# A change to a kernel

A Trainium2 kernel in raw Bass. Each change is traced through the code before it is run; then its result is given, and at the end why.

## The inputs

From the reference program:

~~~python
D_MODEL = 1024
BATCH = 1
SEQ = 256
DEPTH = 2
HEAD_DIM = 64
FOX_HEADS = 4
SB_HEADS = 4
MLA_HEADS = 4
MLA_Q_RANK = 256
MLA_KV_RANK = 128
MLA_NOPE_DIM = 64
MLA_ROPE_DIM = 32
MLA_V_DIM = 128
ROPE_THETA = 10000.0
BLOCK_Q = 128
FOX_W = FOX_HEADS * HEAD_DIM
SB_W = SB_HEADS * HEAD_DIM
MLA_W = MLA_HEADS * MLA_V_DIM
MIX_W = FOX_W + SB_W + MLA_W
IN_SPLITS = (FOX_W, FOX_W, FOX_W, FOX_HEADS, SB_W, SB_W, SB_W, MLA_Q_RANK, MLA_KV_RANK, MLA_ROPE_DIM)
IN_W = sum(IN_SPLITS)
PEER_HEADS = 8
PEER_NKEYS = 128
PEER_EXPERTS = PEER_NKEYS * PEER_NKEYS
PEER_QDIM = 128
PEER_TOPK = 16
TOKEN_CHUNK = 128
PLE_DIM = 256
EPS = 1e-6
kernel_name = "hymba_fox_stickbreak_mla_peer_trunk"
_drawn_inputs = setup_inputs
def setup_inputs(seed: int = 0) -> dict:
    key = jax.random.key(seed)
    ks = jax.random.split(key, 24)
    f32 = jnp.float32
    def normal(k, shape, scale):
        return jax.random.normal(k, shape, f32) * scale
    def gain(k, shape):
        return 1.0 + 0.02 * jax.random.normal(k, shape, f32)
    return {
        "x": normal(ks[0], (BATCH, SEQ, D_MODEL), 1.0),
        "p": normal(ks[1], (DEPTH, BATCH, SEQ, PLE_DIM), 1.0),
        "positions": jnp.broadcast_to(jnp.arange(SEQ, dtype=jnp.int32), (BATCH, SEQ)),
        "norm_mix_g": gain(ks[2], (DEPTH, D_MODEL)),
        "w_in": normal(ks[3], (DEPTH, D_MODEL, IN_W), D_MODEL ** -0.5),
        "b_forget": jax.random.uniform(ks[4], (DEPTH, FOX_HEADS), f32, 1.0, 5.0),
        "mla_q_norm_g": gain(ks[5], (DEPTH, MLA_Q_RANK)),
        "w_uq": normal(ks[6], (DEPTH, MLA_Q_RANK, MLA_HEADS * (MLA_NOPE_DIM + MLA_ROPE_DIM)), MLA_Q_RANK ** -0.5),
        "mla_kv_norm_g": gain(ks[7], (DEPTH, MLA_KV_RANK)),
        "w_ukv": normal(ks[8], (DEPTH, MLA_KV_RANK, MLA_HEADS * (MLA_NOPE_DIM + MLA_V_DIM)), MLA_KV_RANK ** -0.5),
        "mix_out_norm_g": gain(ks[9], (DEPTH, MIX_W)),
        "w_o": normal(ks[10], (DEPTH, MIX_W, D_MODEL), MIX_W ** -0.5),
        "norm_ffn_g": gain(ks[11], (DEPTH, D_MODEL)),
        "peer_w_query": normal(ks[12], (DEPTH, D_MODEL, PEER_HEADS * PEER_QDIM), D_MODEL ** -0.5),
        "peer_sub_keys": normal(ks[13], (DEPTH, PEER_HEADS, 2, PEER_NKEYS, PEER_QDIM // 2), (PEER_QDIM // 2) ** -0.5),
        "peer_u": normal(ks[14], (DEPTH, PEER_EXPERTS, D_MODEL), D_MODEL ** -0.5),
        "peer_v": normal(ks[15], (DEPTH, PEER_EXPERTS, D_MODEL), PEER_HEADS ** -0.5),
        "w_ple": normal(ks[16], (DEPTH, PLE_DIM, D_MODEL), PLE_DIM ** -0.5),
        "ple_norm_g": gain(ks[17], (DEPTH, D_MODEL)),
        "w_ple_gate": normal(ks[18], (DEPTH, D_MODEL, D_MODEL), D_MODEL ** -0.5),
        "final_norm_g": gain(ks[19], (D_MODEL,)),
    }
def setup_inputs(seed=0):
    import zlib
    import numpy as np
    out = dict(_drawn_inputs(seed))
    spreads = {}
    factors = {'mla_q_norm_g': 2.987, 'ple_norm_g': 24.427, 'final_norm_g': 8.086}
    for name, (base, spread) in spreads.items():
        noise = np.random.default_rng([zlib.crc32(name.encode()), seed]).standard_normal(out[name].shape)
        drawn = base * np.exp(spread * noise) if base else spread * noise
        out[name] = __import__('jax').numpy.asarray(drawn.astype(out[name].dtype))
    for name, factor in factors.items():
        out[name] = (out[name] * factor).astype(out[name].dtype)
    return out
~~~

## The kernel

This version passes the check below. Parts that the changes do not touch are left out, as marked.

~~~python
from contextlib import ExitStack
import numpy as np
import concourse.bass as bass
from concourse import mybir
ALU = mybir.AluOpType
ACT = mybir.ActivationFunctionType
AX_X = mybir.AxisListType.X
F32 = mybir.dt.float32
I32 = mybir.dt.int32
U32 = mybir.dt.uint32
P = 128
D = 1024
KT = D // P
SEQ, TILES, DEPTH = 256, 2, 2
STEPS = DEPTH * TILES
HEADS, HD = 4, 64
NOPE, ROPE, VD = 64, 32, 128
QK = NOPE + ROPE
QR, KVR = 256, 128
# ... lines 20 to 22 left out
PH, NKEY, TOPK = 8, 128, 16
# ... lines 24 to 31 left out
CANDIDATES = 4 * TOPK + (TOPK - 4) * 4
# ... lines 33 to 38 stand in the diff
HALF_P, HALF_D = P // 2, D // 2
# ... lines 40 to 45 left out
def layer_tile(s):
    return s // TILES, s % TILES
# ... lines 48 to 62 left out
HOPS = [2, 2, 2, 3, 3, 4, 4, 4, 3, 2.5, 2, 2, 1.5, 1.5]
# ... lines 64 to 73 stand in the diff
    return turns + [2, 2, 96]
def gate_heads(s, c):
    if s == 0:
        return slice(*CHUNKS[s][c])
    return slice(0, PH) if c == len(CHUNKS[s]) - 1 else None
# ... lines 79 to 85 stand in the diff
        total = PAIRS - TAIL if self.step == STEPS - 1 else PAIRS
        a, b = self.sent, round(total * sum(self.turns[:self.n]) / sum(self.turns))
        if self.n < len(self.turns):
            b = max(a, b - self.stream.behind)
        b = max(a, b)
# ... lines 91 to 116 stand in the diff
            if w >= 1:
                parts["front"](w + 1, turn)
# ... lines 119 to 130 left out
def trunk(nc, x, p_t, pos, gains, forget_b, ffn_g, final_g, w_in, w_latent, w_out, w_query, keys,
          rows, w_ple, w_gate, consts, out):
    with ExitStack() as ctx:
        def sb(name, shape, dt=F32):
            return ctx.enter_context(nc.sbuf_tensor(name, shape, dt))
        def sem(name):
            return ctx.enter_context(nc.semaphore(name))
# ... lines 138 to 142 left out
        xc = sb("xc", [P, 2, D])
        wa = sb("wa", [P, 2048])
# ... lines 145 to 148 left out
        row_gain = sb("row_gain", [P, D])
# ... lines 150 to 152 left out
        lifts = sb("lifts", [P, TILES, D])
# ... lines 154 to 157 left out
        qTf = sb("qTf", [P, HEADS, P])
        kTf = sb("kTf", [P, 2, SEQ])
        qTs = sb("qTs", [P, HEADS, P])
        kTs = sb("kTs", [P, 2, SEQ])
# ... lines 162 to 165 left out
        zf = sb("zf", [P, 3, HEADS])
        logf = sb("logf", [P, TILES, HEADS])
# ... lines 168 to 172 left out
        ssq = sb("ssq", [P, 3])
        inv = sb("inv", [P, 4, 3])
# ... lines 175 to 180 left out
        table_spare = sb("table_spare", [P, 1])
# ... lines 182 to 185 left out
        acc = ctx.enter_context(nc.psum_tensor("acc", [P, 2, 512], F32))
        bank = [ctx.enter_context(nc.psum_tensor(f"bank{i}", [P, 512], F32)) for i in range(6)]
        ident = cst[:, C_ID:C_ID + P]
# ... lines 189 to 202 left out
        lat = wa[:, 512:512 + QR + KVR]
        latT = wa[:, 0:3 * P].rearrange("p (k c) -> p k c", k=3)
        rot = wb[:, 0:(HEADS + 1) * ROPE].rearrange("p (h c) -> p h c", h=HEADS + 1)
        rot_p = wa[:, 1024:1024 + 4 * (HEADS + 1) * HALF].rearrange("p (i h c) -> p i h c", i=4, h=HEADS + 1)
        rotated = wa[:, 1600:1600 + (HEADS + 1) * ROPE].rearrange("p (h c) -> p h c", h=HEADS + 1)
        qf = wb[:, 1024:1024 + HEADS * QK].rearrange("p (h c) -> p h c", h=HEADS)
# ... lines 209 to 232 left out
        def query_place(g):
            b, col = ((2, 0), (3, 0), (2, 1), (3, 1), (2, 0))[g]
# ... lines 235 to 238 left out
        def work_slot(hd, s):
            return PH - 1 if (s, hd) == (0, 1) else hd
        def score(hp, s):
# ... lines 242 to 248 stand in the diff
        small_in = sem("small_in")
# ... lines 250 to 252 left out
        row_gain_in = sem("row_gain_in")
# ... lines 254 to 257 left out
        latent_done = sem("latent_done")
# ... lines 259 to 269 left out
        gate_ready = sem("gate_ready")
        dve_done = sem("dve_done")
        act_done = sem("act_done")
# ... lines 273 to 275 left out
        normed = sem("normed")
        turned = sem("turned")
        hT_ready = sem("hT_ready")
        projected = sem("projected")
        ahead_heads = sem("ahead_heads")
        cum_copied = sem("cum_copied")
        slab_in = [sem(f"slab_in{k}") for k in range(KT)]
        slab_used = sem("slab_used")
        latent_r = sem("latent_r")
        ple_r = sem("ple_r")
        heads_ready = sem("heads_ready")
        forget_in = sem("forget_in")
        forget_ln = sem("forget_ln")
        latents_left = sem("latents_left")
        logf_ready = sem("logf_ready")
        cum_ready = sem("cum_ready")
        latent_turned = sem("latent_turned")
        latT_ready = sem("latT_ready")
        latent_copied = sem("latent_copied")
        rotated_ready = sem("rotated_ready")
        full_turned = sem("full_turned")
        full_ready = sem("full_ready")
        scored = sem("scored")
# ... lines 299 to 309 left out
        group_in = sem("group_in")
        group_turned = sem("group_turned")
        group_hT = sem("group_hT")
        out_half = sem("out_half")
        query_half = sem("query_half")
        keys_half = sem("keys_half")
        query_ready = sem("query_ready")
        scores_read = sem("scores_read")
# ... lines 318 to 338 left out
        def leave_banks(s):
            return (bank[2], bank[3]) if s == 1 else (bank[0], bank[1])
        def out_banks(s):
            b = ((1, 3), (4, 0), (5, 2)) if s == 0 else ((2, 3), (4, 5), (0, 1))
            return [([bank[i] for i in pair], slab) for pair, slab in zip(b, (0, 1, 3))]
        order = weight_order()
        block = ctx.enter_context(nc.Block())
# ... lines 346 to 352 stand in the diff
                seen[s.name] = seen.get(s.name, 0) + n
                eng.wait_ge(s, seen[s.name])
            return next_of
        @block.sync
        def _(sp):
# ... lines 358 to 450 left out
        def _(pe):
# ... lines 452 to 460 left out
            def experts(step, k):
                n = step * PAIRS + k
                j = n % RING
                pe.wait_ge(diag_ready, n + 1)
                if step == STEPS - 1 and k >= WHOLE:
                    r = (k - WHOLE) // TAIL
                    for c in range(2):
                        last = pe.matmul(acc[rows_of(c), r, :], diag[:, j, :], ring[:, j, D:][:, cols_of(c)],
                                         start=False, stop=True, skip_group_check=True)
                    last.then_inc(row_used, 1)
                    return
                for r, c in TILES_PE:
                    last = pe.matmul(acc[rows_of(c), r, :], diag[rows_of(r), j, :], ring[rows_of(r), j, D:][:, cols_of(c)],
                                     start=False, stop=True, skip_group_check=True)
                last.then_inc(row_used, 1)
            def begin(w):
                if w >= 1:
# ... lines 478 to 484 stand in the diff
            def turn_half(src, half):
                for k in range(half * KT // 2, (half + 1) * KT // 2):
                    last = pe.transpose(bank[half][:, k % 4 * P:k % 4 * P + P], src[:, k * P:(k + 1) * P], ident)
                last.then_inc(turned, 1)
# ... lines 489 to 557 left out
            def ahead():
                n = ahead_turn[0]
                ahead_turn[0] += 1
# ... lines 561 to 582 stand in the diff
                    pe.matmul(cum[:, 0:HEADS], ones, logf[:, 0, :], start=False, stop=True)
                last = pe.matmul(cum[0:HEADS, P:2 * P], logf[:, t, :], tri_le, start=True, stop=(t == 0))
# ... lines 585 to 597 stand in the diff
                    next_of(held_in[HELD - 1], 16)
                w = held[:, HELD - 1, :] if kept else weights()
                g = min(k, 2)
                first, stop = k <= 2, k != 2
                for c in range(2):
                    for a in range(2):
                        last = pe.matmul(out_banks(s)[g][0][c][:, :], hT[:, 2 * k + a, :],
                                         w[:, a * D + c * 512:a * D + c * 512 + 512],
# ... lines 606 to 616 stand in the diff
                        next_of(held_in[k], 16)
                    for a in range(2):
                        for i, hd in enumerate(heads):
                            last = pe.matmul(query_place(g)[:, i * P:(i + 1) * P],
# ... lines 621 to 631 stand in the diff
                        last = pe.matmul(score(hp, 0), queryT[b:b + 64, query_slot(hd, 0), :],
                                         held_keys[b:b + 64, hd * P:(hd + 1) * P], start=True, stop=True)
                last.then_inc(keys_half, 1)
# ... lines 635 to 665 stand in the diff
                        last = pe.matmul(bank[kt][:, pair * 2 * P:(pair + 1) * 2 * P], kTs[:, pair, kt * P:(kt + 1) * P],
                                         qTs[:, 2 * pair:2 * pair + 2, :], start=True, stop=True)
                last.then_inc(stick_scored, 1)
# ... lines 669 to 674 stand in the diff
                weigh(s, bank[4], probsT, lambda kt, hd: vf[:, kt, hd * HD:(hd + 1) * HD], HD)
# ... lines 676 to 698 left out
                if s == 0:
# ... lines 700 to 714 stand in the diff
# ... lines 715 to 723 left out
                if s == 0:
                    query_group(0)
                    next_of(held_keys_in, 16)
# ... lines 727 to 734 stand in the diff
# ... lines 735 to 761 left out
            def products(l, t, w, b):
# ... lines 763 to 766 left out
# ... lines 767 to 789 stand in the diff
            def lift(s):
# ... lines 791 to 883 left out
        def _(act):
            next_of = waiter(act)
            def experts(step, k):
                n = step * PAIRS + k
                j = n % RING
                act.wait_ge(dotted, n + 1)
                act.activation(gel[:, j:j + 1], pre[:, j:j + 1], ACT.Gelu).then_inc(gelued, 1)
                act.wait_ge(gelued, n + 1)
                g = gate[:, step % 2, k:k + 1]
                if step == STEPS - 1 and k >= WHOLE:
                    act.wait_ge(gate_tail_ready, 4)
                    g = gate_tail[:, k - WHOLE:k - WHOLE + 1]
                act.activation(act_w[:, j:j + 1], g, ACT.Copy,
                               scale=gel[:, j:j + 1]).then_inc(weighted, 1)
                act.wait_ge(weighted, n + 1)
                act.activation(diag[:, j, :], block_id, ACT.Copy, scale=act_w[:, j:j + 1]).then_inc(diag_ready, 1)
            class GatedStream(Stream):
                def __call__(self, step, a, b):
                    if b > a:
                        act.wait_ge(gate_ready, len(CHUNKS[0]) + step if step else min(c + 1 for c, part in enumerate(CHUNKS[0]) if part[1] * TOPK >= b))
                    Stream.__call__(self, step, a, b)
            def exps(s, src, slot, scale):
                l, t = layer_tile(s)
                next_of(peak_ready)
                for hd in range(HEADS):
                    act.activation(src[:, hd, 0:(t + 1) * P], src[:, hd, 0:(t + 1) * P], ACT.Exp,
                                   bias=peak[:, slot, hd:hd + 1], scale=scale,
                                   accum_out=den[:, slot, hd:hd + 1]).then_inc(probs_ready, 1)
            def copy_probsT(s):
                l, t = layer_tile(s)
# ... lines 914 to 923 stand in the diff
                        r = slice(half * HD, (half + 1) * HD)
                        act.activation(pairs[r, :, half, :], q2[r, :, :], ACT.Copy).then_inc(heads_ready, 1)
                    act.activation(kT[:, :, here], b[:, 256:512].rearrange("p (g c) -> p g c", g=2),
                                   ACT.Copy).then_inc(heads_ready, 1)
            ahead_turn = [0]
            def ahead():
                n = ahead_turn[0]
                ahead_turn[0] += 1
                if n == 1:
# ... lines 933 to 941 stand in the diff
            def leave(s, turn):
# ... lines 943 to 951 left out
# ... lines 952 to 963 stand in the diff
                l, t = layer_tile(s)
# ... lines 965 to 971 left out
                for c in range(2):
                    kv = bank[3 + c][:, 0:384].rearrange("p (h c) -> p h c", h=2)
# ... lines 974 to 979 stand in the diff
                next_of(stick_scored)
                for kt in range(t + 1):
                    act.activation(lom[:, kt, :], bank[kt][:, :], ACT.Abs, scale=FOX_SCALE).then_inc(act_done, 1)
                next_of(act_done, t + 1)
                for kt in range(t + 1):
                    act.activation(lom[:, kt, :], lom[:, kt, :], ACT.Exp, scale=-1.0).then_inc(act_done, 1)
                turn()
                next_of(act_done, t + 1)
                for kt in range(t + 1):
                    act.activation(lom[:, kt, :], lom[:, kt, :], ACT.Ln, bias=1.0).then_inc(soft_ready, 1)
                next_of(full_turned)
                act.activation(qTm[0:QK, :, :], bank[4][0:QK, :].rearrange("p (h c) -> p h c", h=HEADS),
                               ACT.Copy).then_inc(full_ready, 1)
# ... lines 993 to 1010 left out
                for c in range(2) if s else ():
                    next_of(query_half)
                    act.activation(queryT[:, 4 * c:4 * c + 4, :], bank[2 + c][:, :].rearrange("p (h c) -> p h c", h=4),
                                   ACT.Copy).then_inc(query_ready, 1)
                turn()
            def copy_query(g):
                a, z = CHUNKS[0][g]
                if g >= 3:
                    act.wait_ge(keys_half, g - 1)
                next_of(query_half)
                act.activation(queryT[:, query_slot(a, 0):query_slot(a, 0) + z - a, :],
# ... lines 1022 to 1033 stand in the diff
                if hs:
                    if (s, c) == (0, 0):
                        next_of(scale_ready)
                    act.activation(best_v[:, hs], best_v[:, hs], ACT.Exp,
# ... lines 1038 to 1055 stand in the diff
                    act.activation(h[rows_of(1), (w - 1) % 2, cols_of(c)], acc[rows_of(c), 1, :],
                                   ACT.Copy).then_inc(acc_read_act, 1)
            def embed(s, turn):
                for _ in EMBED:
                    turn()
                act.activation(table_spare[:], ident[:, 0:1], ACT.Sigmoid).then_inc(act_done, 1)
# ... lines 1062 to 1074 left out
            def tail(row):
                for i in range(TAIL):
                    row(i)
                act.activation(table_spare[:], ident[:, 0:1], ACT.Sigmoid).then_inc(act_done, 1)
# ... lines 1079 to 1081 left out
                act.activation(sig_tail[:, 0, :], bank[2][:, :], ACT.Sigmoid, scale=ffn_r[:, 0:1]).then_inc(tail_sig, 1)
                for i, part in enumerate(gate_parts):
                    act.wait_ge(tail_gated, 2 + i)
                    act.activation(sig_tail[:, 1, i * TAIL_COLS:(i + 1) * TAIL_COLS], part[:, 0:TAIL_COLS], ACT.Sigmoid,
                                   scale=ffn_r[:, 1:2]).then_inc(tail_sig, 1)
                act.wait_ge(tail_scaled, 1)
                act.activation(result_tail[:, 0, :], sig_tail[:, 0, :], ACT.Copy, scale=inv[:, 1, 0:1]).then_inc(act_done, 1)
# ... lines 1089 to 1095 stand in the diff
            next_of = waiter(dve)
            def link(ins):
                ins.then_inc(dve_done, 1)
                next_of(dve_done)
            def experts(step, k):
                n = step * PAIRS + k
                j = n % RING
                dve.wait_ge(row_in[j], (n // RING + 1) * 16)
                u = ring[:, j, 0:D]
                x = xc[:, step % 2, :]
                if step == STEPS - 1 and k >= WHOLE:
                    r = (k - WHOLE) // TAIL
                    dve.wait_ge(xc_tail_ready, 4)
# ... lines 1109 to 1117 stand in the diff
                    if n == 1 and half is ssq:
                        link(dve.tensor_scalar(b, g, g, v, ALU.mult, ALU.mult))
                    else:
                        link(dve.tensor_tensor(a, g, g, ALU.mult))
                        link(dve.tensor_tensor(b, a, v, ALU.mult))
                    last = dve.scalar_tensor_tensor(out=g, in0=b, scalar=1.5, in1=g, op0=ALU.subtract, op1=ALU.mult)
                    s = done if i == 2 else dve_done
                    last.then_inc(s, 1)
                    next_of(s)
# ... lines 1127 to 1129 left out
            def squares(src, i, junk, size, share=1.0):
                link(half_mean(junk, src, i, size, share))
# ... lines 1132 to 1220 left out
            def leave(s, turn):
# ... lines 1222 to 1233 left out
                link(dve.tensor_copy(lat[:, 0:QR], b5[:, 256:512]))
# ... lines 1235 to 1262 stand in the diff
                turn()
                dve.wait_ge(latent_done, s + 1)
# ... lines 1265 to 1271 stand in the diff
                c_, s_ = (a[:, t, :].unsqueeze(1).broadcast_to([P, HEADS + 1, HALF]) for a in (cos, sin))
# ... lines 1273 to 1311 left out
                next_of(attended)
# ... lines 1313 to 1318 stand in the diff
                next_of(probs_ready, HEADS)
                link(dve.reciprocal(den[:, 1, :], den[:, 1, :]))
                dve.tensor_tensor(y[:, 512:1024].rearrange("p (h c) -> p h c", h=HEADS),
                                  bank[5][:, :].rearrange("p (h c) -> p h c", h=HEADS),
                                  den[:, 1, :].unsqueeze(2).broadcast_to([P, HEADS, VD]), ALU.mult).then_inc(normed, 1)
                turn()
                turn()
                if s == 0:
                    next_of(turned)
                    dve.tensor_tensor(hT[:, KT // 2:, :], bank[2][:, :].rearrange("p (k c) -> p k c", k=4),
                                      gn[:, l, G_OUT + KT // 2:G_OUT + KT].unsqueeze(2).broadcast_to([P, 4, P]),
# ... lines 1330 to 1363 stand in the diff
                rsqrt(1)
                scale = dve.tensor_copy(ffn_r[:, s % 2:s % 2 + 1], inv[:, 1, 0:1])
                if s == 0:
                    scale.then_inc(scale_ready, 1)
# ... lines 1368 to 1391 left out
            def keys_top8(s, c):
                a, z = CHUNKS[s][c]
                if s == 0 or c % 2 == 0:
                    next_of(keys_half)
                top8(range(2 * a, 2 * z), top_v, top_i, lambda i: score(i, s))
            def keys_next8(s, c):
                def spare(i):
                    return wb[:, (2 * work_slot(i // 2, s) + i % 2) * P:(2 * work_slot(i // 2, s) + i % 2 + 1) * P]
                a, z = CHUNKS[s][c]
                next8(range(2 * a, 2 * z), top_v, top_i, lambda i: score(i, s), spare, s == 0)
            def choose(s, c, turn):
                l, t = layer_tile(s)
# ... lines 1404 to 1414 stand in the diff
                pairs = wa[:, w0 * 256:(w0 + n) * 256].rearrange("p (h c) -> p h c", h=n)
                lists = top_v[:, halves].rearrange("p (h two) a -> p h two a", two=2)
                full = [P, n, TOPK, TOPK]
                for first, end, other, at in ((0, 4, TOPK, 0), (4, TOPK, 4, 64)):
                    sums = pairs[:, :, at:at + (end - first) * other].rearrange("p h (a b) -> p h a b", b=other)
# ... lines 1420 to 1425 left out
                at = [slice(work_slot(i, s) * 256, work_slot(i, s) * 256 + CANDIDATES) for i in range(PH)]
# ... lines 1427 to 1626 left out
~~~

## The check

Each version is built for the chip and then run in the instruction-level simulator with its race detector on. The run must end, and the outputs must be finite and agree with the reference within bounds. A version can fail by a data race, a semaphore race, a deadlock, NaN or inf, wrong values, a read of memory that it has not written, or a refusal by the build. The simulator fills memory that was never written with NaN and refuses most reads of bytes that still belong to an earlier tile.

## Change 1, to the kernel above

~~~diff
--- before.py
+++ after.py
@@ -33,6 +33,8 @@
 TAIL = 8
 WHOLE = PAIRS - 2 * TAIL
 HALF = ROPE // 2
+AHEAD = 5
+FIRST = 3
 TAIL_COLS = D // 4
 C_ID, C_LE, C_GT, C_STRICT, C_LATER, C_BLOCK, C_FREQ, C_IOTA, C_ONE = 0, 128, 256, 384, 512, 640, 704, 720, 736
 C_W = 737
@@ -64,10 +66,11 @@
 HOPS_LATE = [3, 3, 3, 3, 3.5, 3.5, 3.5, 3, 2.5, 2, 2, 2, 1.5, 1.5]
 REST = [SLAB] * (KT // 2) + [5] + [SLAB] * (KT // 2) + [3]
 CHOOSE = [2.3] * 6
-HEAD = [0.7] * 6
+HEAD = [2.0] + [1.4] * 5
+LATE_LEAVE = [2, 1.5, 2.5]
 EMBED = [3] + [SLAB] * 4
 def window_turns(w):
-    turns = HEAD + CHOOSE * 3 if w == 0 else EMBED
+    turns = HEAD + LATE_LEAVE + CHOOSE * 3 if w == 0 else EMBED
     if w + 1 < STEPS:
         hops = HOPS_LATE if (w + 1) % TILES else HOPS
         return turns + (FRONT + LEAVE if w >= 1 else []) + hops + REST + CHOOSE * len(CHUNKS[w + 1]) + [2]
@@ -79,7 +82,7 @@
 class Shares:
     def __init__(self, stream, step):
         self.stream, self.step, self.turns, self.n = stream, step, window_turns(step), 0
-        self.sent = stream.early if step else 0
+        self.sent = stream.early if step else stream.first
     def __call__(self):
         self.n += 1
         assert self.n <= len(self.turns)
@@ -91,26 +94,25 @@
         self.sent = b
         self.stream(self.step, a, b)
 class Stream:
-    def __init__(self, body, behind=0, early=0):
-        self.body, self.behind, self.early = body, behind, early
+    def __init__(self, body, behind=0, early=0, first=0):
+        self.body, self.behind, self.early, self.first = body, behind, early, first
     def __call__(self, step, a, b):
         for k in range(a, b):
             self.body(step, k)
 def walk(stream, parts):
-    def nothing():
-        pass
     ahead = parts["ahead"]
     parts["front"](0, ahead)
     parts["leave"](0, ahead)
     parts["rest"](0, ahead)
     parts["choose"](0, 0, ahead)
-    parts["leave"](1, nothing)
     for w in range(STEPS):
         parts["begin"](w)
         turn = Shares(stream, w)
         if w == 0:
             for c in range(1, len(CHUNKS[0])):
                 parts["choose"](0, c, turn)
+                if c == 1:
+                    parts["leave"](1, turn)
         if w >= 1:
             parts["embed"](w - 1, turn)
         if w + 1 < STEPS:
@@ -242,7 +244,7 @@
             hd, half = divmod(hp, 2)
             b, col = divmod(hd, 4)
             if s == 0:
-                b, col = ((0, 0), (1, 0), (0, 1), (0, 2), (1, 1), (1, 2), (0, 3), (0, 0))[hd]
+                return bank[half][:, col * P:(col + 1) * P]
             return bank[4 * half + b][:, col * P:(col + 1) * P]
         x_in = [sem(f"x_in{t}") for t in range(TILES)]
         consts_in = sem("consts_in")
@@ -346,7 +348,7 @@
         def wait_products(eng, kind, s, last=KT):
             eng.wait_ge(weight_used, 1 + max(n for n, (a, k, b) in enumerate(order) if (a, b) == (kind, s) and k <= last))
         def front_banks(s):
-            return [acc[:, 0, :], acc[:, 1, :], acc[:, 0, :], acc[:, 1, :]] if s == 1 else [b[:, :] for b in bank[2:6]]
+            return [acc[:, 0, :], acc[:, 1, :], bank[4][:, :], bank[5][:, :]] if s == 1 else [b[:, :] for b in bank[2:6]]
         def waiter(eng):
             seen = {}
             def next_of(s, n=1):
@@ -478,7 +480,7 @@
                     pe.wait_ge(acc_read, 2 * w)
                     pe.wait_ge(acc_read_act, 2 * w)
                 else:
-                    next_of(heads_ready, 2)
+                    next_of(heads_ready, 6)
                 for r, c in TILES_PE:
                     pe.matmul(acc[rows_of(c), r, :], block_id[rows_of(r), :], h[rows_of(r), w % 2, cols_of(c)],
                               start=True, stop=True, skip_group_check=True)
@@ -561,22 +563,16 @@
                 if n == 3:
                     next_of(normed)
                     turn_rows(y)
-                first = {10: (0, 2), 12: (2, 3), 14: (3, 5), 16: (5, 8)}.get(n, (0, 0))
-                if n == 10:
+            def columns(first, end):
+                if first == 0:
                     next_of(hT_ready, 2)
-                for k in range(*first):
+                for k in range(first, end):
                     last = project(1, 0, k, ring[:, k, :], hT_next)
                     if k == KT - 1:
                         last.then_inc(ahead_heads, 1)
-            def leave(s, turn):
-                l, t = layer_tile(s)
-                cum, turned_lat = leave_banks(s)
-                turn()
-                next_of(normed)
-                for k in range(3):
-                    last = pe.transpose(turned_lat[:, k * P:(k + 1) * P], lat[:, k * P:(k + 1) * P], ident)
-                last.then_inc(latent_turned, 1)
-                turn()
+            def sums(s):
+                l, t = layer_tile(s)
+                cum = leave_banks(s)[0]
                 next_of(logf_ready)
                 pe.matmul(cum[:, 0:HEADS], tri_le, logf[:, t, :], start=True, stop=(t == 0))
                 if t:
@@ -585,13 +581,26 @@
                 if t:
                     last = pe.matmul(cum[0:HEADS, P:2 * P], logf[:, 0, :], ones, start=False, stop=True)
                 last.then_inc(cum_ready, 1)
+            def leave(s, turn):
+                l, t = layer_tile(s)
+                turned_lat = leave_banks(s)[1]
+                turn()
+                next_of(normed)
+                for k in range(3):
+                    last = pe.transpose(turned_lat[:, k * P:(k + 1) * P], lat[:, k * P:(k + 1) * P], ident)
+                last.then_inc(latent_turned, 1)
+                turn()
+                if s == 0:
+                    columns(0, 1)
+                    return
+                sums(s)
                 turn()
             def turn_group(g):
                 next_of(group_in)
                 for k in (2 * g, 2 * g + 1):
                     last = pe.transpose(bank[5][:, k * P:(k + 1) * P], y[:, k * P:(k + 1) * P], ident)
                 last.then_inc(group_turned, 1)
-            def project_out(s, k):
+            def project_out(s, k, between=None):
                 l, t = layer_tile(s)
                 kept = k == OUT_HELD
                 if kept and t == 0:
@@ -606,11 +615,18 @@
                                          start=(first and a == 0), stop=(stop and a == 1), skip_group_check=True)
                     if kept:
                         last.then_inc(out_half, 1)
+                    if between and c == 0:
+                        between()
                 if not kept:
                     release(last)
-            def query_group(g):
+            def turn_rest():
+                next_of(normed)
+                for k in range(KT // 2, KT):
+                    last = pe.transpose(bank[2][:, k % 4 * P:k % 4 * P + P], y[:, k * P:(k + 1) * P], ident)
+                last.then_inc(turned, 1)
+            def query_group(g, first=0, end=KT // 2):
                 heads = range(*CHUNKS[0][g])
-                for k in range(KT // 2):
+                for k in range(first, end):
                     if g == 0:
                         if k % (KT // 4) == 0:
                             next_of(hT_ready)
@@ -621,11 +637,12 @@
                                              held[:, k, :][:, a * D + hd * P:a * D + (hd + 1) * P], hT[:, 2 * k + a, :],
                                              start=(k == 0 and a == 0 and i == 0),
                                              stop=(k == KT // 2 - 1 and a == 1), skip_group_check=True)
-                last.then_inc(query_half, 1)
+                if end == KT // 2:
+                    last.then_inc(query_half, 1)
             def keys_group(g):
                 next_of(query_ready)
-                if g >= 2:
-                    pe.wait_ge(scores_read, g - 1)
+                if g >= 1:
+                    pe.wait_ge(scores_read, g)
                 for hd in range(*CHUNKS[0][g]):
                     for half in range(2):
                         b, hp = half * 64, 2 * hd + half
@@ -635,31 +652,39 @@
             def rest(s, turn):
                 l, t = layer_tile(s)
                 if s == 1:
+                    next_of(heads_ready, 2)
                     next_of(lift_copied, 2)
                     pe.wait_ge(scores_read, len(CHUNKS[0]))
                 else:
                     next_of(latT_ready)
-                    next_of(cum_copied)
+                    if s > 0:
+                        next_of(cum_copied)
                     next_of(heads_ready, 8)
                 if t == 0:
                     next_of(held_latent_in, 16)
                 w = held_latent
                 for k in range(2):
                     pe.matmul(bank[2][:, 0:384], latT[:, k, :], w[:, k * 384:(k + 1) * 384], start=(k == 0), stop=(k == 1))
+                if s == 0:
+                    sums(0)
                 for c in range(2):
                     last = pe.matmul(bank[3 + c][:, 0:384], latT[:, 2, :], w[:, 768 + c * 384:768 + (c + 1) * 384],
                                      start=True, stop=True)
                 last.then_inc(latent_done, 1)
                 turn()
+                if s == 0:
+                    next_of(cum_copied)
                 head_scores(s, qTf, kTf, HD, True)
                 turn()
                 next_of(rotated_ready)
-                next_of(latent_copied, 4)
+                next_of(latent_copied, 4 if s else 5)
                 for b, src in ((4, qf), (5, kf)):
                     for hd in range(HEADS):
                         last = pe.transpose(bank[b][0:QK, hd * P:(hd + 1) * P], src[:, hd, :], ident)
                 last.then_inc(full_turned, 1)
                 turn()
+                if s == 0:
+                    columns(1, 2)
                 next_of(peak_ready)
                 for kt in range(t + 1):
                     for pair in range(HEADS // 2):
@@ -669,6 +694,8 @@
                 turn()
                 turn_probs(s, fox_s)
                 turn()
+                if s == 0:
+                    columns(2, AHEAD)
                 turn()
                 next_of(probsT_ready, t + 1)
                 next_of(full_ready, 2)
@@ -700,15 +727,11 @@
                     next_of(group_hT)
                 weigh(s, bank[5], probsT, lambda kt, hd: vm[:, kt, hd, :], VD)
                 if s == 0:
-                    project_out(s, 1)
-                turn()
-                turn()
-                next_of(normed)
-                if s == 0:
-                    for k in range(KT // 2, KT):
-                        last = pe.transpose(bank[2][:, k % 4 * P:k % 4 * P + P], y[:, k * P:(k + 1) * P], ident)
-                    last.then_inc(turned, 1)
-                else:
+                    project_out(s, 1, turn_rest)
+                turn()
+                turn()
+                if s > 0:
+                    next_of(normed)
                     turn_rows(y)
                 turn()
                 for k in range(KT // 2):
@@ -727,8 +750,9 @@
                     keys_group(0)
                     query_group(1)
                     keys_group(1)
-                    next_of(heads_ready, 6)
                     for k in range(KT):
+                        if k >= AHEAD:
+                            columns(k, k + 1)
                         project(1, 1, k, ring[:, k, :], hT_next).then_inc(slab_used, 1)
                     return
                 for k in range(KT // 2):
@@ -767,23 +791,20 @@
                 return last
             def choose(s, c, turn):
                 for i in range(len(CHOOSE)):
-                    if (s, c, i) == (0, 1, 0):
-                        next_of(latT_ready)
-                        next_of(cum_copied)
-                        query_group(2)
-                        keys_group(2)
-                    if (s, c, i) == (0, 1, 4):
-                        query_group(3)
-                    if (s, c, i) == (0, 2, 0):
-                        keys_group(3)
-                    if (s, c, i) == (0, 2, 1):
-                        query_group(4)
-                    if (s, c, i) == (0, 2, 3):
-                        keys_group(4)
-                    if (s, c, i) == (0, 2, 4):
+                    if (s, i) == (0, 1):
+                        if c == 2:
+                            next_of(latT_ready)
+                            next_of(cum_copied)
+                        if 1 <= c <= 3:
+                            query_group(c + 1, 0, KT // 4)
+                    if (s, i) == (0, 2) and 1 <= c <= 3:
+                        query_group(c + 1, KT // 4)
+                    if (s, i) == (0, 4) and 1 <= c <= 3:
+                        keys_group(c + 1)
+                    if (s, c, i) == (0, 3, 5):
                         pe.wait_ge(pT_in[0], 16)
                         products(0, 0, weights(), bank[2:4]).then_inc(lift_made, 1)
-                    if (s, c, i) == (0, 3, 3):
+                    if (s, c, i) == (0, 4, 2):
                         next_of(lift_copied, 2)
                         release(products(0, 1, weights(), bank[2:4]))
                     turn()
@@ -914,10 +935,10 @@
                 next_of(probs_turned)
                 for kt in range(t + 1):
                     act.activation(probsT[:, kt, :], bank[2 + kt][:, :], ACT.Copy).then_inc(probsT_ready, 1)
-            def copy_heads(s):
+            def copy_heads(s, groups=2):
                 l, t = layer_tile(s)
                 here = slice(t * P, (t + 1) * P)
-                for b, qT, kT in zip(front_banks(s), (qTf, qTs), (kTf, kTs)):
+                for b, qT, kT in list(zip(front_banks(s), (qTf, qTs), (kTf, kTs)))[0:groups]:
                     q2 = b[:, 0:256].rearrange("p (g c) -> p g c", g=2)
                     pairs = qT[:].rearrange("p (g two) c -> p g two c", two=2)
                     for half in range(2):
@@ -933,9 +954,8 @@
                     act.wait_ge(angles_ready, 2)
                     act.activation(sin[:], ang[:], ACT.Sin).then_inc(trig_ready, 1)
                     act.activation(cos[:], turns_n[:], ACT.Sin).then_inc(trig_ready, 1)
-                if n == 22:
-                    next_of(ahead_heads)
-                    copy_heads(1)
+                    act.activation(table_spare[:], ident[:, 0:1], ACT.Exp).then_inc(act_done, 1)
+                    next_of(act_done)
             def front(s, turn):
                 for _ in FRONT:
                     turn()
@@ -952,12 +972,15 @@
                 next_of(forget_in)
                 act.activation(zf[:, 2, :], zf[:, 1, :], ACT.Exp, scale=-1.0).then_inc(act_done, 1)
                 next_of(act_done)
-                act.activation(zf[:, 2, :], zf[:, 2, :], ACT.Ln, bias=1.0).then_inc(forget_ln, 1)
+                if s:
+                    act.activation(zf[:, 2, :], zf[:, 2, :], ACT.Ln, bias=1.0).then_inc(forget_ln, 1)
                 if s != 1:
-                    copy_heads(s)
+                    copy_heads(s, 2 if s else 1)
                 next_of(latents_left)
                 for dst, b in zip((vf, vs), front_banks(s)[2:]):
                     act.activation(dst[:, t, :], b[:, 0:256], ACT.Copy).then_inc(heads_ready, 1)
+                if s == 0:
+                    act.activation(zf[:, 2, :], zf[:, 2, :], ACT.Ln, bias=1.0).then_inc(forget_ln, 1)
                 turn()
                 turn()
             def rest(s, turn):
@@ -974,6 +997,9 @@
                     act.activation(kf[:, 2 * c:2 * c + 2, 0:NOPE], kv[:, :, 0:NOPE], ACT.Copy, scale=r).then_inc(latent_copied, 1)
                     act.activation(vm[:, t, 2 * c:2 * c + 2, :], kv[:, :, NOPE:NOPE + VD], ACT.Copy,
                                    scale=r).then_inc(latent_copied, 1)
+                if s == 0:
+                    q3 = bank[2][:, 0:384].rearrange("p (h c) -> p h c", h=HEADS)
+                    act.activation(qf[:, :, 0:NOPE], q3[:, :, 0:NOPE], ACT.Copy, scale=inv[:, 1, 0:1]).then_inc(latent_copied, 1)
                 turn()
                 turn()
                 exps(s, fox_s, 0, FOX_SCALE)
@@ -1022,12 +1048,8 @@
                                query_place(g).rearrange("p (h c) -> p h c", h=z - a), ACT.Copy).then_inc(query_ready, 1)
             def choose(s, c, turn):
                 for i in range(4):
-                    if (s, c, i) == (0, 1, 0):
-                        copy_query(2)
-                    if (s, c, i) == (0, 2, 0):
-                        copy_query(3)
-                    if (s, c, i) == (0, 2, 2):
-                        copy_query(4)
+                    if (s, i) == (0, 3) and 1 <= c <= 3:
+                        copy_query(c + 1)
                     turn()
                 next_of(gate_in)
                 hs = gate_heads(s, c)
@@ -1038,18 +1060,23 @@
                                    scale=ffn_r[:, s % 2:s % 2 + 1]).then_inc(gate_exp, 1)
                 for _ in CHOOSE[4:]:
                     turn()
-                if (s, c) in ((0, 2), (0, 3)):
-                    if c == 2:
+                if (s, c) in ((0, 3), (0, 4)):
+                    if c == 3:
                         next_of(lift_made)
                     else:
                         wait_products(act, "ple", 0)
                     for half in range(2):
-                        act.activation(lifts[:, c - 2, half * 512:(half + 1) * 512], bank[2 + half][:, :],
+                        act.activation(lifts[:, c - 3, half * 512:(half + 1) * 512], bank[2 + half][:, :],
                                        ACT.Copy).then_inc(lift_copied, 1)
             def begin(w):
                 if w == 0:
                     act.activation(table_spare[:], ident[:, 0:1], ACT.Gelu).then_inc(act_done, 1)
                     next_of(act_done)
+                    act.wait_ge(gate_ready, 1)
+                    for k in range(FIRST):
+                        experts(0, k)
+                    next_of(ahead_heads)
+                    copy_heads(1)
                     return
                 act.wait_ge(row_used, w * PAIRS)
                 for c in range(2):
@@ -1089,7 +1116,7 @@
                 next_of(act_done)
                 for c in range(2):
                     act.dma_start(out[P:P + HALF_P, cols_of(c)], result_tail[rows_of(c), 0, :]).then_inc(stored, 16)
-            walk(GatedStream(experts, 1), {"front": front, "leave": leave, "rest": rest, "choose": choose, "embed": embed, "lift": lift,
+            walk(GatedStream(experts, 1, first=FIRST), {"front": front, "leave": leave, "rest": rest, "choose": choose, "embed": embed, "lift": lift,
                           "begin": begin, "finish": lambda t: None, "ahead": ahead, "tail": tail})
         @block.vector
         def _(dve):
@@ -1109,9 +1136,9 @@
                     x = xc_tail[r]
                 dve.tensor_tensor_reduce(out=u, in0=u, in1=x, scale=1.0, scalar=0.0,
                                          op0=ALU.mult, op1=ALU.add, accum_out=pre[:, j:j + 1]).then_inc(dotted, 1)
-            def rsqrt(n, done=dve_done, half=ssq):
-                v = half[:, 0:n]
-                g, a, b = (inv[:, i, 0:n] for i in range(1, 4))
+            def rsqrt(n, done=dve_done, half=ssq, at=0):
+                v = half[:, at:at + n]
+                g, a, b = (inv[:, i, at:at + n] for i in range(1, 4))
                 link(dve.tensor_scalar(g.bitcast(U32), v.bitcast(U32), 1, None, ALU.logical_shift_right))
                 link(dve.tensor_scalar(g.bitcast(I32), g.bitcast(I32), -1.0, float(0x5ef759df - 2 ** 31), ALU.mult, ALU.add))
                 for i in range(3):
@@ -1235,28 +1262,41 @@
                 dve.tensor_copy(lat[:, QR:], b4[:, 260:388]).then_inc(normed, 1)
                 dve.tensor_copy(rot[:, HEADS, :], b4[:, 388:420]).then_inc(latents_left, 1)
                 next_of(latents_left)
-                if s == 1:
-                    keys_top8(0, 1)
-                turn()
-                next_of(forget_ln)
-                dve.scalar_tensor_tensor(out=logf[:, t, :], in0=z, scalar=0.0, in1=zf[:, 2, :], op0=ALU.min,
-                                         op1=ALU.subtract).then_inc(logf_ready, 1)
+                if s == 0:
+                    stick_heads()
+                turn()
                 next_of(latent_turned)
                 dve.tensor_tensor(latT[:], leave_banks(s)[1][:, 0:384].rearrange("p (k c) -> p k c", k=3),
                                   gn[:, l, G_Q:G_Q + 3].unsqueeze(2).broadcast_to([P, 3, P]),
                                   ALU.mult).then_inc(latT_ready, 1)
-                if s == 1:
-                    keys_next8(0, 1)
+                squares(lat[:, 0:QR], 0, wa[:, 1024:1024 + QR], QR)
+                squares(lat[:, QR:], 1, wa[:, 1024:1024 + KVR], KVR)
+                if s == 0:
+                    forgets(s)
+                rsqrt(2, latent_r)
+                if s > 0:
+                    forgets(s)
                 turn()
                 next_of(cum_ready)
                 cum = leave_banks(s)[0]
                 link(dve.tensor_scalar(F8[:], cum[:, 0:HEADS], 1.0 / FOX_SCALE, None, ALU.mult))
                 dve.tensor_scalar(FT[0:HEADS, t * P:(t + 1) * P], cum[0:HEADS, P:2 * P], -1.0 / FOX_SCALE, None,
                                   ALU.mult).then_inc(cum_copied, 1)
-                squares(lat[:, 0:QR], 0, wa[:, 1024:1024 + QR], QR)
-                squares(lat[:, QR:], 1, wa[:, 1024:1024 + KVR], KVR)
-                rsqrt(2, latent_r)
-                turn()
+                next_of(cum_copied)
+                turn()
+            def stick_heads():
+                b = front_banks(0)[1]
+                q2 = b[:, 0:256].rearrange("p (g c) -> p g c", g=2)
+                pairs = qTs[:].rearrange("p (g two) c -> p g two c", two=2)
+                for half in range(2):
+                    r = slice(half * HD, (half + 1) * HD)
+                    dve.tensor_copy(pairs[r, :, half, :], q2[r, :, :]).then_inc(heads_ready, 1)
+                dve.tensor_copy(kTs[:, :, 0:P], b[:, 256:512].rearrange("p (g c) -> p g c", g=2)).then_inc(heads_ready, 1)
+            def forgets(s):
+                l, t = layer_tile(s)
+                next_of(forget_ln)
+                dve.scalar_tensor_tensor(out=logf[:, t, :], in0=zf[:, 0, :], scalar=0.0, in1=zf[:, 2, :], op0=ALU.min,
+                                         op1=ALU.subtract).then_inc(logf_ready, 1)
             def rest(s, turn):
                 l, t = layer_tile(s)
                 here = slice(t * P, (t + 1) * P)
@@ -1265,7 +1305,8 @@
                 q3 = bank[2][:, 0:384].rearrange("p (h c) -> p h c", h=HEADS)
                 r = inv[:, 1, 0:1]
                 link(dve.tensor_scalar(rot[:, 0:HEADS, :], q3[:, :, NOPE:QK], r, None, ALU.mult))
-                link(dve.tensor_scalar(qf[:, :, 0:NOPE], q3[:, :, 0:NOPE], r, None, ALU.mult))
+                if s > 0:
+                    link(dve.tensor_scalar(qf[:, :, 0:NOPE], q3[:, :, 0:NOPE], r, None, ALU.mult))
                 if s == 0:
                     dve.wait_ge(trig_ready, 2)
                 x1, x2 = rot[:, :, 0:HALF], rot[:, :, HALF:ROPE]
@@ -1313,6 +1354,12 @@
                 dve.tensor_copy(y[:, 256:512], bank[4][:, 256:512]).then_inc(group_in, 1)
                 if s == 0:
                     copy_group(1, l)
+                    next_of(group_in, 2)
+                    for i in range(2):
+                        squares(y[:, i * 256:(i + 1) * 256], i, wa[:, 512:768], 256)
+                    rsqrt(2)
+                    next_of(row_gain_in, 16)
+                    add_out(0, 0)
                 turn()
                 turn()
                 next_of(attended)
@@ -1330,34 +1377,44 @@
                                       ALU.mult).then_inc(hT_ready, 1)
                 else:
                     copy_hT(gn[:, l, G_OUT:G_OUT + KT])
-                next_of(group_in, 2)
-                bounds = ((0, 256), (256, 512), (512, 1024))
-                for i, (a, b) in enumerate(bounds):
-                    squares(y[:, a:b], i, wa[:, a:b], b - a)
-                rsqrt(len(bounds))
-                for _ in range(KT // 2):
-                    turn()
-                if t == 0:
-                    next_of(row_gain_in, 16)
-                xs = xc[:, s % 2, :]
-                for i, (banks, slab) in enumerate(out_banks(s)):
-                    if i < 2:
-                        wait_products(dve, "out", s, slab)
-                    for c in range(2):
-                        if i == 2:
-                            next_of(out_half)
-                        part = h[:, t, c * 512:(c + 1) * 512]
-                        link(dve.scalar_tensor_tensor(out=part, in0=banks[c][:, :], scalar=inv[:, 1, i:i + 1],
-                                                      in1=part, op0=ALU.mult, op1=ALU.add))
-                        if i == 2:
-                            dve.tensor_tensor(xs[:, c * 512:(c + 1) * 512], part, row_gain[:, c * 512:(c + 1) * 512],
-                                              ALU.mult).then_inc(normed, 1)
+                if s == 0:
+                    squares(y[:, 512:1024], 2, wa[:, 512:1024], 512)
+                    rsqrt(1, at=2)
+                    add_out(0, 1)
+                    add_out(0, 2)
+                else:
+                    next_of(group_in, 2)
+                    bounds = ((0, 256), (256, 512), (512, 1024))
+                    for i, (a, b) in enumerate(bounds):
+                        squares(y[:, a:b], i, wa[:, a:b], b - a)
+                    rsqrt(len(bounds))
+                    for _ in range(KT // 2):
+                        turn()
+                    if t == 0:
+                        next_of(row_gain_in, 16)
+                    for i in range(3):
+                        add_out(s, i)
                 turn()
                 copy_hT(None)
                 if s:
                     scale_rows(s)
                 for _ in range(KT // 2 + 1):
                     turn()
+            def add_out(s, i):
+                l, t = layer_tile(s)
+                xs = xc[:, s % 2, :]
+                banks, slab = out_banks(s)[i]
+                if i < 2:
+                    wait_products(dve, "out", s, slab)
+                for c in range(2):
+                    if i == 2:
+                        next_of(out_half)
+                    part = h[:, t, c * 512:(c + 1) * 512]
+                    link(dve.scalar_tensor_tensor(out=part, in0=banks[c][:, :], scalar=inv[:, 1, i:i + 1],
+                                                  in1=part, op0=ALU.mult, op1=ALU.add))
+                    if i == 2:
+                        dve.tensor_tensor(xs[:, c * 512:(c + 1) * 512], part, row_gain[:, c * 512:(c + 1) * 512],
+                                          ALU.mult).then_inc(normed, 1)
             def scale_rows(s):
                 xs = xc[:, s % 2, :]
                 squares(h[:, s % TILES, :], 0, wa[:, 0:D], D)
@@ -1404,11 +1461,9 @@
                 h0, n = CHUNKS[s][c][0], CHUNKS[s][c][1] - CHUNKS[s][c][0]
                 w0 = work_slot(h0, s)
                 hs = slice(h0, h0 + n)
-                if (s, c) != (0, 1):
-                    keys_top8(s, c)
-                turn()
-                if (s, c) != (0, 1):
-                    keys_next8(s, c)
+                keys_top8(s, c)
+                turn()
+                keys_next8(s, c)
                 turn()
                 halves = slice(2 * h0, 2 * (h0 + n))
                 link(dve.tensor_copy(top_f[:, halves], top_i[:, halves]))
~~~

### Trace

1. Hunks, in order.
- Constants AHEAD=5, FIRST=3; HEAD weights raised; LATE_LEAVE adds 3 turns to window 0.
- Shares/Stream: `first` sets the starting count of step 0. walk: `leave(1, turn)` follows `choose(0,1)`.
- `score(hp, 0)`: now bank[0]/bank[1] by half, column hd%4. `front_banks(1)`: acc0, acc1, bank4, bank5.
- PE: begin(0) waits heads_ready 6; projection split into `columns`; `sums` split from leave, moved into rest(0) for s=0; `turn_rest` put inside project_out(0,1); query_group divisible; keys_group waits scores_read g; choose schedule moved.
- ACT: copy_heads limited to one group at s=0, Ln moved, qf copy from bank[2], Exp warm-up, begin(0) runs three experts and copy_heads(1), lifts moved to c=3,4.
- DVE: rsqrt `at`, stick_heads, forgets, earlier squares, add_out split, choose(0,1) in its normal place.

2. heads_ready at s=0. ACT: `copy_heads(s, 2 if s else 1)` gives 3, the vf/vs loop 2. DVE stick_heads gives 2+1=3. PE rest(0) waits 8, the full sum, so no partial mix can meet it. The next six come from copy_heads(1), behind `next_of(ahead_heads)`, which PE increments at column 7, after that wait. PE begin(0) then reaches 14, and rest(1) takes the last two, 16. The counts and their order agree.

3. stick_heads operands. Reads bank[3] on both 64-partition halves, FP32, legal on DVE; writes qTs and kTs. ACT meanwhile reads bank[2]. ACT touches bank[4]/[5] only after latents_left, after DVE's reads of them. Could the zero fill of qTs be unordered with the new writer? The fill and its semaphore are in omitted lines, so this stays unresolved.

4. Can columns(0,1) in leave(0) block for ever? It needs hT_ready 2, thus turn_rows(y) at ahead turn 3 on PE and DVE's copy. PE makes two turns in leave(0) before it. The length of FRONT and DVE's ahead body are left out. In the shown old code turn_half uses bank[0]/[1] and the latent transposes bank[1], which fits turn 3 being early, in front; that is indirect. The accumulation target is acc, and hT_ready closes the transposes' reads. project(1,0) goes on using the slab resident in ring until slab_used, incremented only by project(1,1).

5. Column coverage: leave (0,1), rest (1,2), (2,5), then `if k >= AHEAD` gives 5, 6, 7. All eight run once, and k=7 increments ahead_heads. Dropping the third turn of PE leave(0) only shifts ahead's count; n=10..16 no longer matter there, and ACT's n=22 is gone.

6. sums(0): PE rest(0) waits latT_ready, and sums waits logf_ready. DVE issues latT, squares, forgets, and forgets needs ACT's Ln, which needs latents_left already given. DVE then waits cum_ready, while PE's bank[2] matmuls need nothing further from DVE. `next_of(cum_copied)` precedes head_scores. No cycle. For s=1, cum_copied is taken in choose(0,2); s=2,3 take it in rest.

7. qf on ACT. `q3 = bank[2]` with scale inv[:,1,0:1]; latent_copied becomes 2·2+1=5 and PE waits 5 before transposing qf. DVE writes only rotary columns, disjoint from 0:NOPE. But DVE also reads bank[2] for `rot`, with no semaphore between the two reads. The Trainium skill's PSUM page counts ScalarE and VectorE reads of one bank and quadrant as a collision. ACT performs four copies from banks 3 and 4 first, whereas DVE's read of 128 columns is its first after latent_done. Overlap needs DVE to be late. Both are reads, so no data dependence is violated. This remains the main exposure.

8. rest(0) DVE. After copy_group(1), squares on y groups 0 and 1, rsqrt(2), add_out(0,0) waiting the use of out slab 0. That slab depends on group_hT already given. add_out(0,0) reads banks 1, 3, group 1 banks 4, 0, group 2 banks 5, 2. PE's turn_rest writes bank[2] between the two columns of slab 1 (banks 4 and 0), before group 2 starts. It waits normed, which DVE gives after attended and probs_ready; neither waits on slab 1. DVE waits `turned`, then overwrites nothing PE still needs. `rsqrt(1, at=2)` works on column 2 of inv, leaving column 1 intact for add_out(0,1). n==1 with ssq uses v as a [P,1] scalar: legal.

9. front_banks(1) in bank[4]/[5]: project(1,1,k) runs after query_group(0), which took hT_ready following copy_hT(None), hence after every add_out. Scores for s=0 are now banks 0/1 and queries 2/3, so 4/5 keep their sums until leave(1). begin(0) overwrites acc only after copy_heads(1).

10. Scores: keys_group(1) waits scores_read 1, from DVE choose(0,0), whose increment of it needs keys_half 1 only. Head 4 reuses column 0, behind scores_read 3. rest(1) waits for all.

11. leave(1) after choose(0,1): cum=bank[2], latent=bank[3]. PE's keys_group(2) at turn 4 has already taken query_ready for bank[2]; bank[3]'s query was read before keys_group(1). Query group 3 at choose(0,2) turn 1 follows latT_ready and cum_copied. SBUF: latT is wa 0:384 and rot wb 0:160; head 1 uses slot 7 and heads 2 upward start at 512.

12. begin(0) on ACT: gate_ready 1 comes from choose(0,0); dotted 1..3 come from DVE's early turns in choose(0,1), before it can need ACT's exponential, if the weights give three by then. HEAD's first turns of 2, 1.4, 1.4, 1.4 are 6.2 units; FRONT, SLAB and CHUNKS[1] are unseen, but a sum near 180 with 128 pairs gives four. These ACT experts wait on nothing that PE does after its wait for heads_ready, so that wait is served. Rows need slab_used, incremented before PE begin.

13. Copies at i=3: PE has issued query_group(c+1) at i=1,2, and its turns there need only ACT turns 0 and 1. keys_half 2 and 3 for groups 3 and 4 are already given. products at (3,5) and (4,2) use banks 2/3 after keys_group(4); ACT lifts at c=3,4 write lifts 0 and 1, and PE takes lift_copied twice.

14. Weighing: no certain fault appears. Riskiest is ACT's new read of bank[2] beside DVE's, closed only by ACT's four earlier copies in queue order; its dependants are closed by `next_of(latent_copied, 4 if s else 5)`. Next come the unseen zero fill and the unseen ahead turns. The forecast is a pass, with a bank conflict as the chief alternative.

Verdict before the run: it passes the check (chance of passing: 66 in 100).

### Result

The version failed with a data race.

~~~text
PsumBankConflict: PSUM bank conflict (core 0): Activation READ(bank2) and the earlier DVE READ(bank2) both use PSUM bank 4, partitions 0-31, and nothing orders them: the earlier instruction is DVE instruction #69 and engine Activation is only synchronized with DVE instructions through #66.
Prior Instruction I-10076 : DVE TensorScalarPtr wait:S[latent_done]>=1 out=[dt.float32@wb_set:[[2048, 128], [1, 128]]] in=[dt.float32@bank2_set+64:[[512, 128], [96, 4], [1, 32]], dt.float32@inv_set+3:[[12, 128], [1, 1]]] op0=AluOpType.mult reverse0=False op1=AluOpType.bypass reverse1=False apply_transpose=False is_tensor_scalar_addr=False is_scalar_tensor_tensor=False is_tensor_tensor_scan=False negate_second_output=False  update:S[dve_done]++1
Current Instruction I-6361 : ACT Activation out=[dt.float32@wb_set+1024:[[2048, 128], [96, 4], [1, 64]]] in=[dt.float32@bank2_set:[[512, 128], [96, 4], [1, 64]], 0, dt.float32@inv_set+3:[[12, 128], [1, 1]], 0] func=ActivationFunctionType.Copy  update:S[latent_copied]++1
~~~

## Trying a fix

Step 7 found it: DVE #69 reads `bank2` at +64 for `rot`; ACT's later `qf` read uses the same PSUM bank (number 4), yet ACT is synchronized only through DVE #66. ACT needs a count from the `rot` read itself, which keeps `qf` on ACT.

~~~diff
--- before.py
+++ after.py
@@ -295,4 +295,5 @@
         latT_ready = sem("latT_ready")
         latent_copied = sem("latent_copied")
+        rot_read = sem("rot_read")
         rotated_ready = sem("rotated_ready")
         full_turned = sem("full_turned")
@@ -1000,4 +1001,5 @@
                 if s == 0:
                     q3 = bank[2][:, 0:384].rearrange("p (h c) -> p h c", h=HEADS)
+                    next_of(rot_read)
                     act.activation(qf[:, :, 0:NOPE], q3[:, :, 0:NOPE], ACT.Copy, scale=inv[:, 1, 0:1]).then_inc(latent_copied, 1)
                 turn()
@@ -1305,5 +1307,6 @@
                 q3 = bank[2][:, 0:384].rearrange("p (h c) -> p h c", h=HEADS)
                 r = inv[:, 1, 0:1]
-                link(dve.tensor_scalar(rot[:, 0:HEADS, :], q3[:, :, NOPE:QK], r, None, ALU.mult))
+                dve.tensor_scalar(rot[:, 0:HEADS, :], q3[:, :, NOPE:QK], r, None, ALU.mult).then_inc(rot_read, 1)
+                next_of(rot_read)
                 if s > 0:
                     link(dve.tensor_scalar(qf[:, :, 0:NOPE], q3[:, :, 0:NOPE], r, None, ALU.mult))
~~~

ACT now reads `bank[2]` only after DVE's `rot` read has completed, while DVE keeps its own wait for `rot`. DVE needs nothing from this `qf` copy before that read, so no cycle is visible. Later increments follow the counted one on DVE. `dve_done` loses one count per step, harmless if only `link` and similar waits count it. The main risk is a second fault that this early conflict hid in the much reordered remainder. Chance of passing: 66 in 100.

The patched version passed the check.

The run confirms that the ordered version passes the check, with no further fault found there; it was not run on a chip. The patch cures the fault: ACT's `qf` copy starts after DVE's `rot` read has completed. It gives up only an overlap of two reads that the bank does not allow. `rot_read` is also incremented at later steps, where ACT does not wait on it; DVE waits on each count itself, so those increments come after the one that ACT's wait counts. Whether anything besides `link` and similar waits counts `dve_done` cannot be read in full, since lines are left out; that it does no harm here rests on the pass.

## Why change 1 failed

The rule that decides the case stands in the Trainium skill's PSUM page: two engines on one bank and quadrant need an order, read against read included, whatever the columns. Before the change both reads of `bank[2]` were DVE's, in one queue.

By that page a chip would raise `PSUM_COLLISION` if the two reads overlapped, and colliding readers mostly get wrong data.

The trace in hindsight. Step 7 found the pair and its rule and called it "the main exposure", but did not count it as a fault. It set against it that "ACT performs four copies from banks 3 and 4 first" and "Both are reads, so no data dependence is violated". Both statements are true, and neither gives an order: time spent on earlier copies is not a semaphore, and the rule it cited does not need a data dependence. `link` increments only `dve_done`, and the printed part of ACT's `rest` has no wait on DVE's `rot` read. The start of that function is left out; the message confirms that no wait there reaches the read. Step 14 then said that queue order closed the risk and forecast a pass. PE's wait of 5 on `latent_copied` orders only PE.

Step 12's "sum near 180" was assumed without the omitted lists. Its assertion that these ACT experts wait on nothing that PE does after its wait for heads_ready rested on omitted DMA lines too. Step 10's "behind scores_read 3" for head 4 is a guess, since the contents of CHUNKS are not printed. Step 3's zero fill stayed unresolved from the printed lines; the patched version passed with the same `stick_heads` code.

To carry over. When a PSUM access is moved to another engine while the first engine keeps an access to the same bank and quadrant, look for an order between the two, by a semaphore directly or through a chain of waits. Different columns, reads on both sides, or earlier instructions in one queue do not order them.
